# A change to a kernel

A Trainium2 kernel in Tile for eight cores. Each change is traced through the code before it is run; then its result is given, and at the end why.

## The inputs

From the reference program:

~~~python
D_MODEL = 2048
BATCH = 1
SEQ = 256
DEPTH = 1
CHUNK = 64
NORM_EPS = 1e-6
RWKV_HEAD_DIM = 64
RWKV_HEADS = D_MODEL // RWKV_HEAD_DIM
RWKV_DECAY_LORA = 96
RWKV_AAA_LORA = 96
RWKV_GATE_LORA = 256
RWKV_GN_EPS = 64e-5
GDN_HEAD_DIM = 128
GDN_HEADS = D_MODEL // GDN_HEAD_DIM
GDN_CONV = 4
D_FF = -(-8 * D_MODEL // (3 * 256)) * 256
RWKV_SPLITS = (D_MODEL, D_MODEL, D_MODEL, RWKV_DECAY_LORA, RWKV_AAA_LORA, RWKV_GATE_LORA)
RWKV_COLS = sum(RWKV_SPLITS)
IN_SPLITS = (RWKV_COLS, 3 * D_MODEL, D_MODEL, GDN_HEADS, GDN_HEADS, D_MODEL, D_MODEL)
IN_COLS = sum(IN_SPLITS)
kernel_name = 'hybrid_rwkv7_gdn_sandwich_block'
_drawn_inputs = setup_float32
def setup_float32(seed: int = 0) -> dict:
    key = jax.random.key(0)
    ks = jax.random.split(key, 26)
    L, D = DEPTH, D_MODEL
    nrm = lambda kk, shape, s: s * jax.random.normal(kk, shape, jnp.float32)
    gain = lambda kk, shape: 1.0 + nrm(kk, shape, 0.05)
    dt = jnp.exp(jax.random.uniform(ks[21], (L, GDN_HEADS), jnp.float32, math.log(1e-3), math.log(1e-1)))
    return {
        'x': nrm(ks[0], (BATCH, SEQ, D), 1.0),
        'norm_mix_pre': gain(ks[1], (L, D)),
        'norm_mix_post': gain(ks[2], (L, D)),
        'norm_ffn_pre': gain(ks[3], (L, D)),
        'norm_ffn_post': gain(ks[4], (L, D)),
        'w_in': nrm(ks[5], (L, D, IN_COLS), D ** -0.5),
        'rwkv_mix': jax.random.uniform(ks[6], (L, RWKV_COLS), jnp.float32),
        'rwkv_w0': jnp.linspace(-5.0, 1.0, D, dtype=jnp.float32)[None, :] + nrm(ks[7], (L, D), 0.1),
        'rwkv_w2': nrm(ks[8], (L, RWKV_DECAY_LORA, D), 0.1 * RWKV_DECAY_LORA ** -0.5),
        'rwkv_a0': nrm(ks[9], (L, D), 0.1),
        'rwkv_a2': nrm(ks[10], (L, RWKV_AAA_LORA, D), 0.1 * RWKV_AAA_LORA ** -0.5),
        'rwkv_g2': nrm(ks[11], (L, RWKV_GATE_LORA, D), RWKV_GATE_LORA ** -0.5),
        'rwkv_k_k': 0.85 + nrm(ks[12], (L, D), 0.05),
        'rwkv_k_a': gain(ks[13], (L, D)),
        'rwkv_r_k': nrm(ks[14], (L, RWKV_HEADS, RWKV_HEAD_DIM), 0.1),
        'rwkv_ln_w': gain(ks[15], (L, D)),
        'rwkv_ln_b': nrm(ks[16], (L, D), 0.02),
        'gdn_conv_w': nrm(ks[17], (L, GDN_CONV, 3 * D), GDN_CONV ** -0.5),
        'gdn_a_log': jnp.log(jax.random.uniform(ks[18], (L, GDN_HEADS), jnp.float32, 1.0, 16.0)),
        'gdn_dt_bias': dt + jnp.log(-jnp.expm1(-dt)),
        'gdn_norm_w': gain(ks[19], (L, GDN_HEAD_DIM)),
        'w_out': nrm(ks[20], (L, D, D), D ** -0.5),
        'ffn_w_gate': nrm(ks[22], (L, D, D_FF), D ** -0.5),
        'ffn_w_up': nrm(ks[23], (L, D, D_FF), D ** -0.5),
        'ffn_w_down': nrm(ks[24], (L, D_FF, D), D_FF ** -0.5),
    }
def setup_float32(seed=0):
    import zlib
    import numpy as np
    out = dict(_drawn_inputs(seed))
    spreads = {}
    factors = {'rwkv_w2': 8.0, 'rwkv_k_k': 4.411, 'rwkv_ln_b': 5.102}
    for name, (base, spread) in spreads.items():
        noise = np.random.default_rng([zlib.crc32(name.encode()), seed]).standard_normal(out[name].shape)
        drawn = base * np.exp(spread * noise) if base else spread * noise
        out[name] = jnp.asarray(drawn.astype(out[name].dtype))
    for name, factor in factors.items():
        out[name] = (out[name] * factor).astype(out[name].dtype)
    return out
def setup_inputs():
    return {k: jnp.asarray(v).astype(jnp.bfloat16) for k, v in setup_float32(0).items()}
~~~

## The kernel

This version passes the check below. Parts that the changes do not touch are left out, as marked.

~~~python
import numpy as np
import ml_dtypes
import concourse.bass as bass
from concourse import mybir
from concourse.kernels.custom_comms import mesh
BF = mybir.dt.bfloat16
F32 = mybir.dt.float32
U16 = mybir.dt.uint16
A = mybir.ActivationFunctionType
M = mybir.AluOpType
AXL = mybir.AxisListType
G8 = [list(range(8))]
AX = ("core_a", "core_b", "hbm")
D = 2048
KC = 16
CDEC = -0.5 * float(np.exp(-0.5))
def input_shard_spec():
    s = {}
    for n in ["rwkv_w0", "rwkv_a0", "rwkv_k_k", "rwkv_k_a", "rwkv_ln_w", "rwkv_ln_b",
              "gdn_a_log", "gdn_dt_bias", "norm_mix_post", "norm_ffn_post"]:
        s[n] = (None, AX)
    s["rwkv_r_k"] = (None, AX, None)
    for n in ["rwkv_w2", "rwkv_a2", "rwkv_g2", "w_out", "ffn_w_gate", "ffn_w_up", "ffn_w_down"]:
        s[n] = (None, None, AX)
    return s
# ... lines 26 to 45 left out
def kernel(tc, ins, outs):
    nc = tc.nc
    V, S, P, T = nc.vector, nc.scalar, nc.gpsimd, nc.tensor
    SP = nc.sync
# ... lines 50 to 53 left out
    with ExitStack() as es:
# ... lines 55 to 61 left out
        def proj_ps():
            return pj.tile([128, 512], F32, name="proj", tag="proj")
        def sc_ps(t=None):
            if t is None:
                t = "AB"[sc_ps.n % 2]
                sc_ps.n += 1
            return ps.tile([128, 512], F32, name="sc" + t, tag="sc" + t)
        sc_ps.n = 0
        def tr_ps():
            return pt.tile([128, 1024], BF, name="tr", tag="tr")
        def sm_ps():
            return pm.tile([128, 512], F32, name="sm", tag="sm")
        es_early = ExitStack()
        erl = es_early.enter_context(tc.sbuf_pool(name="early", bufs=1, side="right"))
        def eb(shape, dt, name, tag=None):
            return erl.tile(shape, dt, name=name, tag=tag or name)
        es_rec = ExitStack()
        cur = [es_rec.enter_context(tc.sbuf_pool(name="rec", bufs=1))]
        def sb(shape, dt, name, tag=None, bufs=None):
            return cur[0].tile(shape, dt, name=name, tag=tag or name, bufs=bufs)
        def fl(ap):
            n = len(ap.shape)
            if n == 3:
                return ap.rearrange("p a b -> p (a b)")
            if n == 4:
                return ap.rearrange("p a b c -> p (a b c)")
            return ap
        def run(*gens):
            gens = list(gens)
            while gens:
                for g in list(gens):
                    try:
                        next(g)
                    except StopIteration:
                        gens.remove(g)
        st_ = {}
        BG = []
        def pump(n=1):
            for _ in range(n):
                for g in list(BG):
                    if next(g, StopIteration) is StopIteration:
                        BG.remove(g)
        def chain(*gens):
            for g in gens:
                yield from g
# ... lines 107 to 109 left out
        mk = cp.tile([128, len(names), 128], BF, name="mk")
        idt = cp.tile([128, 128], BF, name="idt")
        ident = idt[:]
        x_tm = sb([128, 2, 2048], BF, "x_tm", tag="xm")
        rowsA = cp.tile([16, 128], BF, name="rowsA")
        neghalf = cp.tile([128, 16], F32, name="neghalf")
        epst = cp.tile([128, 1], F32, name="epst")
        ones1 = cp.tile([128, 1], BF, name="ones1")
        mf = cp.tile([128, 2, 128], F32, name="mf")
        rowsB = cp.tile([10, 128], BF, name="rowsB")
        rowm = cp.tile([1, 448], BF, name="rowm")
        mix3 = cp.tile([3, 256], BF, name="mix3")
        vec = cp.tile([128, 20], F32, name="vec")
        MK = {n: mk[:, i, :] for i, n in enumerate(names)}
        identf, trif = mf[:, 0, :], mf[:, 1, :]
        wlo = wp.tile([128, KC, 60], BF, name="wlo")
        xn = sb([128, KC, 256], BF, "xn")
        xss = sb([128, 2], F32, "xss")
        vecA = cp.tile([128, 16], F32, name="vecA")
        rowsC = cp.tile([21, 128], BF, name="rowsC")
        agb = cp.tile([128, 2, 2], BF, name="agb")
        cvr = cp.tile([4, 3, 256], BF, name="cvr")
# ... lines 132 to 134 left out
        rst = cp.tile([128, 4, 128], BF, name="rst")
        pq = eb([128, 3, 2, 259], BF, "pq")
        w13 = kp.tile([128, 3, 256], BF, name="w13")
        xt0 = kp.tile([128, 2048], BF, name="xt0")
        xo = kp.tile([128, 2, 256], BF, name="xo")
        RZ = [sb([128, 5, 4, 128], BF, "RZ%d" % g) for g in range(2)]
        def wtile(name):
            wtile.n += 1
            return wp.tile([128, KC, 256], BF, name=name, tag="w%d" % ((wtile.n - 1) % 7))
        wtile.n = 0
        def wload(name, c0, w=None):
            if w is None:
                w = wtile(name)
            SP.dma_start(out=w[:], in_=w_in[:, :, bass.ds(pid_s * 256 + c0, 256)])
            return w
        def rsq(src, n, scale, eps, name, dt=F32):
            t = sb([128, n], F32, name + "_t")
            V.tensor_scalar(t[:], src, scale, eps, M.mult, M.add)
            r = sb([128, n], dt, name + "_r")
            P.tensor_tensor(r[:], t[:], neghalf[:, 0:n], M.pow)
            return r
        def rsqA(src, n, scale, eps, name):
            t = sb([128, n], F32, name + "_t")
            S.activation(t[:], src, A.Sqrt, scale=scale, bias=eps)
            r = sb([128, n], F32, name + "_r")
            V.reciprocal(r[:], t[:])
            return r
# ... lines 162 to 164 left out
        with tc.manual_schedule():
# ... lines 166 to 171 left out
            actw = cp.tile([128, 1], F32, name="actw")
# ... lines 173 to 212 left out
            tps = [tr_ps(), pj.tile([128, 1024], BF, name="xtp", tag="proj"), pj.tile([128, 1024], BF, name="xtp", tag="proj"),
                   ps.tile([128, 1024], BF, name="xtp", tag="scA")]
# ... lines 215 to 246 left out
            MM = sb([128, 2, 4, 2, 2, 128], BF, "MM", tag="xm")
            MKT = MM[:, 0]
            MBT = MM[:, 1]
# ... lines 250 to 258 left out
        def proj_g(res, w, c0=0, m0=128, m1=128, c1=128, step=8):
            pp = proj_ps()
            res.append(pp)
            n = 0
            for m, (c, w_) in enumerate(((c0, m0), (c1, m1))):
                for k in range(KC):
                    T.matmul(pp[0:w_, m * 256:(m + 1) * 256], w[:, k, c:c + w_], xn[:, k, :], start=k == 0, stop=k == KC - 1)
                    n += 1
                    if n % step == 0:
                        yield
        def proj(w, c0=0, m0=128, m1=128, c1=128):
            res = []
            for _ in proj_g(res, w, c0, m0, m1, c1):
                pump()
            return res[0]
        def shiftmix(out, src, np_, mc, oc):
            S.activation(out[0:np_, :], src[0:np_, :], A.Identity, scale=oc[0:np_])
            V.scalar_tensor_tensor(out[0:np_, 1:256], src[0:np_, 0:255], mc[0:np_], out[0:np_, 1:256], M.mult, M.add)
        def shiftmix2(dst, src, i0, di):
            for j in range(2):
                S.activation(dst[:, j, :], src[:, j * 256:(j + 1) * 256], A.Identity, scale=omm[:, i0 + di * j:i0 + di * j + 1])
            for j in range(2):
                V.scalar_tensor_tensor(dst[:, j, 1:256], src[:, j * 256:j * 256 + 255], vec[:, i0 + di * j:i0 + di * j + 1], dst[:, j, 1:256], M.mult, M.add)
        def col(i, src=None):
            return (src or vec)[:, i:i + 1]
        es_lo.close()
        hwall = [kp.tile([128, 8, 256], BF, name="hwall%d" % c) for c in range(2)]
        mall = [kp.tile([128, 8, 256], BF, name="mall%d" % c) for c in range(2)]
        ssa = [kp.tile([128, 8, 1], F32, name="ssa%d" % c) for c in range(2)]
        ss2a = [kp.tile([128, 8, 1], F32, name="ss2a%d" % c) for c in range(2)]
# ... lines 289 to 291 left out
        def ag(dst, src, cc=cc, sems=sems_a):
            s_ = sems.pop(0)
            cc.remote_dma_broadcast_einops(dst, src, remote_sem=s_, repeat="R p f -> S p R f")
            cc.wait_inc(s_, 16, acquire=[dst])
        wk = wload("wk", 2048, wk_)
        w2a2 = wp.tile([96, 2, 256], BF, name="w2a2")
# ... lines 298 to 301 left out
        g2 = wp.tile([128, 2, 256], BF, name="g2")
        SP.dma_start(out=g2[:], in_=ins["rwkv_g2"][0].rearrange("(k p) c -> p k c", p=128))
        wz = wload("wz", 6592 + 6144)
        wga = wload("wga", 14816)
        wgb = wload("wgb", 14816 + 2048)
        be = sb([128, 2, 2], F32, "be")
        S.activation(be[:], ba[:, :, 0:2], A.Tanh, scale=0.5)
# ... lines 309 to 330 left out
        cvw = cp.tile([128, 24], F32, name="cvw")
        V.tensor_copy(cvw[:], trc[:, 0:24])
        dg = kp.tile([128, 24, 128], BF, name="dg", tag="dgx")
        def gproj(g, w):
            res = []
            yield from proj_g(res, w)
            S.activation(pq[:, g, :, 3:259], res[0][:].rearrange("p (h t) -> p h t", h=2), A.Identity)
            for i in range(g * 8, g * 8 + 8):
                V.tensor_scalar(dg[:, i, :], ident, cvw[:, i:i + 1], None, M.mult)
        def conv(g, nm):
            cps = sc_ps()
            for h in range(2):
                for tap in range(4):
                    T.matmul(cps[:, h * 256:(h + 1) * 256], dg[:, (g * 2 + h) * 4 + tap, :], pq[:, g, h, tap:tap + 256], start=tap == 0, stop=tap == 3)
            t_ = sb([128, 512], BF, "tsil", bufs=2)
            S.activation(t_[:], cps[:], A.Tanh, scale=0.5)
            s2 = eb([128, 2, 256], BF, "s2" + nm)
            V.scalar_tensor_tensor(fl(s2[:]), t_[:], 1.0, cps[:], M.add, M.mult)
            return s2
        run(gproj(1, wgk))
        k2 = conv(1, "k")
        run(gproj(0, wgq))
        q2 = conv(0, "q")
        trb = tr_ps()
# ... lines 355 to 364 left out
        omm = cp.tile([128, 20], F32, name="omm")
        V.tensor_scalar(omm[:], vec[:], -1.0, 1.0, M.mult, M.add)
        hv = cp.tile([128, 4], F32, name="hv")
        V.tensor_scalar(hv[:], vec[:, 0:4], 0.5, None, M.mult)
        nvec = cp.tile([128, 10], F32, name="nvec")
        V.tensor_scalar(nvec[:], vec[:, 0:10], -1.0, None, M.mult)
        blkrk = cp.tile([128, 2, 128], BF, name="blkrk")
# ... lines 372 to 417 left out
        S.activation(scl[:], scl[:], A.Exp, scale=CDEC)
        run(gproj(2, wgv))
        v2 = conv(2, "v")
        qh = sb([128, 2, 256], BF, "qh")
# ... lines 422 to 426 left out
        QK = sb([128, 4, 128], BF, "QK")
        Xb = sb([128, 4, 128], BF, "Xb")
        Kd = sb([128, 2, 128], BF, "Kd")
        def gdn_scores():
# ... lines 431 to 445 left out
            GB = sc_ps()
# ... lines 447 to 452 left out
            V.tensor_scalar(ngc[:], gc[:], -1.0, None, M.mult)
            dTi = st_["dTi"] = sb([128, 4, 128], BF, "dTi")
            for q in range(4):
                S.activation(dTi[:, q, :], GB[:, q * 128:(q + 1) * 128], A.Exp, bias=ngc[:, q:q + 1])
# ... lines 457 to 482 left out
            NT = sb([128, 4, 128], BF, "NT")
# ... lines 484 to 493 left out
        def gdn_tok():
            pqk = sc_ps()
            for c in range(2):
                for h in range(2):
                    q = c * 2 + h
                    cs = slice(c * 128, (c + 1) * 128)
                    T.matmul(pqk[:, q * 128:(q + 1) * 128], kh[:, h, cs], qh[:, h, cs], start=True, stop=True)
            dTi = st_["dTi"]
            V.tensor_tensor(fl(QK[:]), pqk[:], fl(dTi[:]), M.mult)
            yield
# ... lines 504 to 515 left out
        def levels(g):
            tg = "A" if g == 0 else "B"
            gs = slice(g * 4, g * 4 + 4)
            Tc, Yc = T0[:, gs, :], Y0[:, gs, :]
            for li, b in enumerate((2, 4, 8, 16, 32)):
                def half(ap, w):
                    return ap.rearrange("p (n w b) -> p n w b", w=2, b=b)[:, :, w, :]
                def half4(ap, w):
                    return ap.rearrange("p q (n w b) -> p q n w b", w=2, b=b)[:, :, :, w, :]
                def ps4(t):
                    return t[:, 0:256].rearrange("p (q n b) -> p q n b", q=4, b=b)
                R = RZ[g % 2][:, li]
                p1 = sc_ps(tg)
                for q in range(4):
                    T.matmul(p1[:, q * 64:(q + 1) * 64], Nn[:, g * 4 + q, :], half(Yc[:, q, :], 1), start=True, stop=True)
                V.copy_predicated(half4(R, 1), half(MK["u%d" % b], 1).unsqueeze(1).to_broadcast([128, 4, 64 // b, b]).bitcast(U16), ps4(p1))
                yield
                p3 = sc_ps(tg)
                for q in range(4):
                    T.matmul(p3[:, q * 64:(q + 1) * 64], Tc[:, q, :], half(R[:, q, :], 1), start=True, stop=True)
                p2 = sc_ps(tg)
                for q in range(4):
                    T.matmul(p2[:, q * 64:(q + 1) * 64], R[:, q, :], half(Tc[:, q, :], 0), start=True, stop=True)
                S.activation(half4(Yc, 1), ps4(p3), A.Identity)
                if g < 2:
                    S.activation(half4(Tc, 0), ps4(p2), A.Identity)
                else:
                    V.tensor_copy(half4(Tc, 0), ps4(p2))
                if g == 2:
                    P.tensor_copy(R, ident.unsqueeze(1).to_broadcast([128, 4, 128]))
                yield
            p1 = sc_ps(tg)
            for q in range(4):
                T.matmul(p1[0:64, q * 64:(q + 1) * 64], Nn[64:128, g * 4 + q, 0:64], Yc[64:128, q, 64:128], start=True, stop=True)
            R6 = sb([64, 4, 64], BF, "R6%d" % g)
            S.activation(fl(R6[:]), p1[0:64, 0:256], A.Identity)
            yield
            p3 = sc_ps(tg)
            for q in range(4):
                T.matmul(p3[0:64, q * 64:(q + 1) * 64], Tc[0:64, q, 0:64], R6[:, q, :], start=True, stop=True)
            V.tensor_copy(Yc[0:64, :, 64:128], p3[0:64, 0:256].rearrange("p (q t) -> p q t", q=4))
            yield
        run(gdn_scores())
        BG += [levels(2), gdn_tok()]
        pk = proj(wk)
        k_ = sb([128, 2, 256], BF, "k_")
# ... lines 562 to 570 left out
            S.activation(sqk[:, j, :], k_[:, j, :], A.Square, scale=col(KK + j))
        sm1 = sm_ps()
        for tt in range(2):
            for j in range(2):
                o = (tt * 2 + j) * 2
                T.matmul(sm1[:, o:o + 2], sqk[:, j, tt * 128:(tt + 1) * 128], MK["hind"][:, 0:2], start=True, stop=True)
        rn = rsq(sm1[:, 0:8], 8, 1.0, 1e-6, "rn", BF)
        rne = sb([128, 8, 64], BF, "rne")
        V.tensor_copy(rne[:], rn[:].unsqueeze(2).to_broadcast([128, 8, 64]))
        trc = tr_ps()
        T.transpose(trc[:, 0:21], rowsC[:], idt[0:21, 0:21])
        vecC = cp.tile([128, 21], F32, name="vecC")
        S.activation(vecC[:], trc[:, 0:21], A.Identity)
        LNW, LNB, GNW = 0, 2, 20
        wff = vecC[:, 4:20]
        rnb = sc_ps()
        for tt in range(2):
            for j in range(2):
                o = (tt * 2 + j) * 2
                T.matmul(rnb[:, (j * 2 + tt) * 128:(j * 2 + tt + 1) * 128], fl(rne[:, o:o + 2, :]), ident,
                         start=True, stop=True)
        kkh = sb([128, 4, 128], BF, "kkh")
        V.tensor_tensor(fl(kkh[:]), fl(kk_[:]), rnb[:], M.mult)
        RA = sb([128, 2, 2, 2, 128], BF, "RA")
        r4 = r_[:].rearrange("p j (c t) -> p (j c) t", c=2)
        RAv = RA[:].rearrange("p j c w t -> p (j c) w t")
        V.tensor_tensor(RAv[:, :, 1, :], kkh[:], ep[:, :, 0:128], M.mult)
        Bt_ = sb([128, 2, 2, 128], BF, "Bt_")
        Bv = Bt_[:].rearrange("p j c t -> p (j c) t")
        V.tensor_tensor(Bv, an[:].rearrange("p j (c t) -> p (j c) t", c=2), kkh[:], M.mult)
        V.tensor_tensor(Bv, Bv, em[:], M.mult)
        V.tensor_tensor(RAv[:, :, 0, :], r4, ep[:, :, 1:129], M.mult)
        kf = sb([128, 2, 256], BF, "kf")
        for j in range(2):
            S.activation(kf[:, j, :], an[:, j, :], A.Identity, scale=col(KA + j, nvec), bias=col(KA + j, omm))
        V.tensor_tensor(kf[:], kf[:], k_[:], M.mult)
        Kt_ = sb([128, 2, 2, 128], BF, "Kt_")
        V.tensor_tensor(Kt_[:].rearrange("p j c t -> p (j c) t"), kf[:].rearrange("p j (c t) -> p (j c) t", c=2), em[:], M.mult)
        q1 = sb([128, 2, 256], BF, "q1")
        V.tensor_tensor(q1[:], r_[:], kf[:], M.mult)
        pump(2)
        def mask_bc(i, n):
            return mk[:, i, :].unsqueeze(1).to_broadcast([128, n, 128]).bitcast(U16)
        iLE, iGT, iL1, iU1 = (names.index(n_) for n_ in ("le", "gt", "l1", "u1"))
        def hsel(t, c, h2):
            return t[:, c * 4:c * 4 + 4, :].rearrange("p (j h) t -> p h j t", h=2)[:, h2]
        def scores(c, tg):
            for h2 in range(2):
                hp = slice(h2 * 64, h2 * 64 + 64)
                pn = sc_ps(tg)
                for j in range(2):
                    T.matmul(pn[:, j * 128:(j + 1) * 128], RA[hp, j, c, 1, :], Bt_[hp, j, c, :], start=True, stop=True)
                pb = sc_ps(tg)
                for j in range(2):
                    T.matmul(pb[:, j * 256:(j + 1) * 256], Bt_[hp, j, c, :], RA[hp, j, c, :, :].rearrange("p w t -> p (w t)"), start=True, stop=True)
                yield
                pn4 = pn[:, 0:256].rearrange("p (j t) -> p j t", j=2)
                V.copy_predicated(hsel(Nn, c, h2), mask_bc(iGT, 2), pn4)
                V.copy_predicated(hsel(T0, c, h2), mask_bc(iL1, 2), pn4)
                pb4 = pb[:].rearrange("p (j w t) -> p j w t", j=2, w=2)
                V.copy_predicated(hsel(Y0, c, h2), mask_bc(iU1, 2), pb4[:, :, 1, :])
                V.copy_predicated(MBT[:, :, c, 0, :].rearrange("p (j h) t -> p h j t", h=2)[:, h2], mask_bc(iLE, 2), pb4[:, :, 0, :])
        def scores_k(c, tg):
            for h2 in range(2):
                hp = slice(h2 * 64, h2 * 64 + 64)
                pkk = sc_ps(tg)
                for j in range(2):
                    T.matmul(pkk[:, j * 256:(j + 1) * 256], Kt_[hp, j, c, :], RA[hp, j, c, :, :].rearrange("p w t -> p (w t)"), start=True, stop=True)
                yield
                for j in range(2):
                    V.copy_predicated(MKT[:, j * 2 + h2, c, :, :].rearrange("p w t -> p (w t)"), mk[:, iLE:iLE + 2, :].rearrange("p w t -> p (w t)").bitcast(U16),
                                      pkk[:, j * 256:(j + 1) * 256])
        def vside():
            res = []
            yield from proj_g(res, wv)
            pv = res[0]
            v_ = sb([128, 2, 256], BF, "v_")
            shiftmix2(v_, pv[:], MIX + 2, 3)
            tv = tr_ps()
            for c in range(2):
                for j in range(2):
                    T.transpose(tv[:, (c * 2 + j) * 128:(c * 2 + j + 1) * 128], v_[:, j, c * 128:(c + 1) * 128], ident)
            Vt = st_["Vt"] = sb([128, 2, 256], BF, "Vt")
            S.activation(fl(Vt[:]), tv[:, 0:512], A.Identity)
            yield
            tk = tr_ps()
            for i, t_ in enumerate((Kt_, Bt_)):
                for j in range(2):
                    T.transpose(tk[:, (i * 2 + j) * 128:(i * 2 + j + 1) * 128], t_[:, j, 0, :], ident)
            KBt = st_["KBt"] = sb([128, 2, 256], BF, "KBt")
            S.activation(fl(KBt[:]), tk[:, 0:512], A.Identity)
            yield
            bo = sc_ps("B")
            for j in range(2):
                T.matmul(bo[:, j * 256:(j + 1) * 256], blkrk[:, j, :], q1[:, j, :], start=True, stop=True)
            bv = st_["bv"] = sb([128, 512], BF, "bv")
            V.tensor_tensor(bv[:], bo[:], fl(v_[:]), M.mult)
            for j in range(2):
                S.activation(bv[:, j * 256:(j + 1) * 256], bv[:, j * 256:(j + 1) * 256], A.Identity, bias=col(LNB + j, vecC))
            ogp = sc_ps("B")
            for j in range(2):
                for k in range(2):
                    T.matmul(ogp[:, j * 256:(j + 1) * 256], g2[:, k, j * 128:(j + 1) * 128], sg[:, k, :], start=k == 0, stop=k == 1)
            og = st_["og"] = sb([128, 2, 256], BF, "og")
            S.activation(fl(og[:]), ogp[:], A.Identity)
        ya = sb([128, 2, 256], BF, "ya")
        S0p = sb([128, 2, 128], BF, "S0p")
        z2 = sb([128, 2, 256], BF, "z2")
        def gate_g(w, nm, dst, c):
            pp = proj_ps()
            for m in range(2):
                for k in range(KC):
                    T.matmul(pp[:, m * 128:(m + 1) * 128], w[:, k, m * 128:(m + 1) * 128], xn[:, k, c * 128:(c + 1) * 128], start=k == 0, stop=k == KC - 1)
                    if k % 8 == 7 and (m, k) != (1, KC - 1):
                        yield
            t_ = sb([128, 2, 128], BF, "tg" + nm, tag="tsil", bufs=2)
            S.activation(fl(t_[:]), pp[:, 0:256], A.Tanh, scale=0.5)
            cs = slice(c * 128, (c + 1) * 128)
            src = pp[:, 0:256].rearrange("p (j t) -> p j t", j=2) if nm == "z" else dst[:, :, cs]
            V.scalar_tensor_tensor(dst[:, :, cs], t_[:], 1.0, src, M.add, M.mult)
            yield
        def gate(w, nm, dst, c):
            run(gate_g(w, nm, dst, c))
        def rw_x(c):
            xp = sc_ps("A")
            for j in range(2):
                if c == 1:
                    T.matmul(xp[:, j * 128:(j + 1) * 128], RA[:, j, 1, 1, :], S0p[:, j, :], start=True, stop=False, skip_group_check=True)
                for h2 in range(2):
                    h = j * 2 + h2
                    T.matmul(xp[:, h * 64:(h + 1) * 64], MKT[:, h, c, 1, :], Vt[:, c, h * 64:(h + 1) * 64], start=c == 0, stop=True, skip_group_check=True)
            Xs = st_["Xs%d" % c] = sb([128, 256], BF, "Xs", bufs=2)
            S.activation(Xs[:], xp[:, 0:256], A.Identity)
            yield
        def rw_out(c):
            Xs = st_["Xs%d" % c]
            tg = "AB"[c]
            up = sc_ps(tg)
            yp = sc_ps(tg)
            for j in range(2):
                if c == 1:
                    T.matmul(yp[:, j * 128:(j + 1) * 128], RA[:, j, 1, 0, :], S0p[:, j, :], start=j == 0, stop=False, skip_group_check=True)
                for h2 in range(2):
                    h = j * 2 + h2
                    hs = slice(h * 64, (h + 1) * 64)
                    T.matmul(yp[:, hs], MKT[:, h, c, 0, :], Vt[:, c, hs], start=c == 0 and h == 0, stop=False, skip_group_check=True)
            for h in range(4):
                T.matmul(up[:, h * 64:(h + 1) * 64], Y0[:, c * 4 + h, :], Xs[:, h * 64:(h + 1) * 64], start=True, stop=True)
            U_ = sb([128, 256], BF, "U_", bufs=2)
            S.activation(U_[:], up[:, 0:256], A.Identity)
            yield
            for h in range(4):
                hs = slice(h * 64, (h + 1) * 64)
                T.matmul(yp[:, hs], MBT[:, h, c, 0, :], U_[:, hs], start=False, stop=True, skip_group_check=True)
            bs = sb([128, 4, 6], F32, "bs", bufs=2)
            st = sb([128, 4, 2], F32, "st", bufs=2)
            for h in range(4):
                V.bn_stats(bs[:, h, :], yp[:, h * 64:(h + 1) * 64])
            for h in range(4):
                V.bn_aggr(st[:, h, :], bs[:, h, :])
            rs = rsq(st[:, :, 1], 4, 1.0, 64e-5, "gn%d" % c)
            yc = sb([128, 4, 64], F32, "yc")
            V.tensor_tensor(yc[:], yp[:, 0:256].rearrange("p (h t) -> p h t", h=4), st[:, :, 0:1].to_broadcast([128, 4, 64]), M.subtract)
            if c == 0:
                sps = sc_ps(tg)
                for j in range(2):
                    js = slice(j * 128, (j + 1) * 128)
                    T.matmul(sps[:, js], KBt[:, 0, js], Vt[:, 0, js], start=True, stop=False)
                    T.matmul(sps[:, js], KBt[:, 1, js], U_[:, js], start=False, stop=True)
                for j in range(2):
                    V.scalar_tensor_tensor(S0p[:, j, :], sps[:, j * 128:(j + 1) * 128], scl[:, j:j + 1], MK["blk"], M.mult, M.mult)
            yield
            yn = sb([128, 4, 64], BF, "yn", bufs=2)
            V.tensor_tensor(yn[:], yc[:], rs[:].unsqueeze(2).to_broadcast([128, 4, 64]), M.mult)
            yield
            ty = tr_ps()
            for j in range(2):
                T.transpose(ty[:, j * 128:(j + 1) * 128], fl(yn[:])[:, j * 128:(j + 1) * 128], ident)
            cs = slice(c * 128, (c + 1) * 128)
            V.tensor_tensor(ya[:, :, cs], ty[:, 0:256].rearrange("p (j t) -> p j t", j=2), og[:, :, cs], M.mult)
            V.tensor_tensor(mx[:, c], ya[:, :, cs], yb[:, :, cs], M.add)
            yield
        Sg = sb([128, 2, 128], BF, "Sg")
        mx = kp.tile([128, 2, 2, 128], BF, name="mx")
        hgn = cp.tile([128, 1], F32, name="hgn")
        V.tensor_scalar(hgn[:], vecC[:, GNW:GNW + 1], 0.5, None, M.mult)
        yb = sb([128, 2, 256], BF, "yb")
        def gd_out(c):
            if c == 0:
                Xc = Xb[:, 0:2, :]
            else:
                wps = sc_ps("BA"[c])
                for h in range(2):
                    T.matmul(wps[:, h * 128:(h + 1) * 128], kh[:, h, 128:256], Sg[:, h, :], start=True, stop=True)
                for h in range(2):
                    T.matmul(wps[:, 256 + h * 128:256 + (h + 1) * 128], qh[:, h, 128:256], Sg[:, h, :], start=True, stop=True)
                X1 = sb([128, 2, 128], BF, "X1")
                for h in range(2):
                    V.scalar_tensor_tensor(X1[:, h, :], wps[:, h * 128:(h + 1) * 128], nbeg[:, h:h + 1], Xb[:, 2 + h, :], M.mult, M.add)
                o1b = sb([128, 2, 128], F32, "o1b")
                for h in range(2):
                    S.activation(o1b[:, h, :], wps[:, 256 + h * 128:256 + (h + 1) * 128], A.Identity, scale=egc[:, 2 + h:3 + h])
                Xc = X1[:]
                yield
            up = sc_ps("BA"[c])
            for h in range(2):
                T.matmul(up[:, h * 128:(h + 1) * 128], Y0[:, 8 + c * 2 + h, :], Xc[:, h, :], start=True, stop=True)
            Ug = sb([128, 2, 128], BF, "Ug", bufs=2)
            V.tensor_copy(fl(Ug[:]), up[:, 0:256])
            yield
            if c == 0:
                sgp = sc_ps("BA"[c])
                for h in range(2):
                    T.matmul(sgp[:, h * 128:(h + 1) * 128], Kd[:, h, :], Ug[:, h, :], start=True, stop=True)
                S.activation(fl(Sg[:]), sgp[:, 0:256], A.Identity)
            op = sc_ps("BA"[c])
            for h in range(2):
                T.matmul(op[:, h * 128:(h + 1) * 128], QK[:, c * 2 + h, :], Ug[:, h, :], start=True, stop=True)
            O = sb([128, 2, 128], F32, "O", bufs=2)
            if c == 0:
                V.tensor_copy(fl(O[:]), op[:, 0:256])
            else:
                V.tensor_tensor(fl(O[:]), op[:, 0:256], fl(o1b[:]), M.add)
            oss = sb([128, 2], F32, "oss", bufs=2)
            jk = sb([128, 128], BF, "jk")
            for h in range(2):
                S.activation(jk[:], O[:, h, :], A.Square, accum_out=oss[:, h:h + 1])
            yield
            ro = rsq(oss[:], 2, 1.0 / 128, 1e-6, "ro%d" % c)
            yield
            On = sb([128, 2, 128], BF, "On", bufs=2)
            for h in range(2):
                V.tensor_scalar(On[:, h, :], O[:, h, :], ro[:, h:h + 1], None, M.mult)
            yield
            to = tr_ps()
            for h in range(2):
                T.transpose(to[:, h * 128:(h + 1) * 128], On[:, h, :], ident)
            cs = slice(c * 128, (c + 1) * 128)
            S.activation(yb[:, :, cs], to[:, 0:256].rearrange("p (h t) -> p h t", h=2), A.Identity, scale=hgn[:])
            yield
        wo = wp.tile([128, KC, 256], BF, name="wo", tag="w2")
        SP.dma_start(out=wo[:], in_=ins["w_out"][0].rearrange("(k p) c -> p k c", p=128))
        SP.dma_start(out=xt0[:], in_=ins["x"][0, 0:128, :])
        fg, fu = (ins[n_][0].rearrange("(k p) c -> p k c", p=128) for n_ in ("ffn_w_gate", "ffn_w_up"))
        def wslot(nm, i):
            return wp.tile([128, KC, 256], BF, name=nm, tag="w%d" % i)
        G0, U0, G1_ = wslot("G0", 3), wslot("U0", 4), wslot("G1", 5)
        SP.dma_start(out=G0[:], in_=fg[:, :, 0:256])
        SP.dma_start(out=U0[:], in_=fu[:, :, 0:256])
        SP.dma_start(out=G1_[:], in_=fg[:, :, 256:512])
        def wsel(i, m, k):
            if i < 4:
                return ((G0, U0), (G1_, U1))[i // 2][m][:, k, i % 2 * 128:i % 2 * 128 + 128]
            return (W4 if i == 4 else W5)[:, k, m * 128:(m + 1) * 128]
        fd = ins["ffn_w_down"][0].rearrange("(r q) c -> r q c", r=8)
        def fold(c):
            cs = slice(c * 128, (c + 1) * 128)
            bvc = bv[:].rearrange("p (j t) -> p j t", j=2)[:, :, cs]
            V.tensor_tensor(bvc, bvc, og[:, :, cs], M.mult)
            for j in range(2):
                S.activation(og[:, j, cs], og[:, j, cs], A.Identity, scale=col(LNW + j, vecC))
            V.tensor_tensor(yb[:, :, cs], yb[:, :, cs], z2[:, :, cs], M.mult)
            V.tensor_tensor(yb[:, :, cs], yb[:, :, cs], bvc, M.add)
            yield
        ywb = kp.tile([128, 256], BF, name="ywb")
        htm = kp.tile([128, 2, 256], F32, name="htm")
        jk2 = kp.tile([128, 256], BF, name="jk2")
        def wout(c):
            yop = proj_ps()
            for k in range(KC):
                T.matmul(yop[:, 0:256], mall[c][:, k // 2, (k % 2) * 128:(k % 2 + 1) * 128], wo[:, k, :], start=k == 0, stop=k == KC - 1)
                if k % 4 == 3 and k < KC - 1:
                    yield
            ssl = kp.tile([128, 1], F32, name="ssl%d" % c)
            S.activation(jk2[:], yop[:, 0:256], A.Square, accum_out=ssl[:])
            ag(ssa[c][:], ssl[:])
            if c == 0:
                V.tensor_tensor(ywb[:], yop[:, 0:256], w13[:, 0, :], M.mult)
                ag(hwall[0][:], ywb[:])
            V.tensor_tensor(htm[:, c, :], yop[:, 0:256], w13[:, 0, :], M.mult)
            yield
        def send_mx(c):
            ag(mall[c][:], fl(mx[:, c]))
        run(scores(0, "A"), *BG)
        BG.clear()
        es_early.close()
        late = es.enter_context(tc.sbuf_pool(name="late", bufs=1, side="right", reuse_waits="tile"))
        U1 = late.tile([128, KC, 256], BF, name="U1")
        W4 = late.tile([128, KC, 256], BF, name="W4")
        W5 = late.tile([128, KC, 128], BF, name="W5")
        SP.dma_start(out=U1[:], in_=fu[:, :, 256:512])
        SP.dma_start(out=W4[:, :, 0:128], in_=fg[:, :, 512:640])
        SP.dma_start(out=W4[:, :, 128:256], in_=fu[:, :, 512:640])
        SP.dma_start(out=W5[:, :, 0:64], in_=fg[:, :, 640:704])
        SP.dma_start(out=W5[:, :, 64:128], in_=fu[:, :, 640:704])
        run(levels(0))
        run(vside(), scores_k(0, "B"))
        Vt, KBt, bv, og = (st_[n] for n in ("Vt", "KBt", "bv", "og"))
        run(rw_x(0))
        gate(wz, "z", z2, 0)
        run(gd_out(0))
        gate(wga, "a", og, 0)
        gate(wgb, "b", z2, 0)
        run(fold(0))
        run(rw_out(0))
        gate(wz, "z", z2, 1)
        hx0 = kp.tile([128, KC, 128], BF, name="hx0", tag="dgx")
        dra = kp.tile([128, 128], BF, name="dra")
        def total(src, nm, eps):
            t_ = sb([128, 1], F32, nm)
            V.tensor_reduce(t_[:], src[:].rearrange("p r t -> p t r"), AXL.X, M.add)
            if eps is None:
                return rsqA(t_[:], 1, 1.0 / D, epst[:, 0:1], nm + "r")
            return rsq(t_[:], 1, 1.0 / D, eps, nm + "r")
        def bcast(r):
            bp = sm_ps()
            T.matmul(bp[:, 0:128], r[:, 0:1].to_broadcast([128, 128]), identf, start=True, stop=True)
            return bp
        ra = [None, None]
        def h_mm(b):
            hp = sc_ps("A")
            for kk in range(4):
                k = b * 4 + kk
                T.matmul(hp[:, kk * 128:(kk + 1) * 128], xt0[:, k * 128:(k + 1) * 128], ident, start=True, stop=False)
                T.matmul(hp[:, kk * 128:(kk + 1) * 128], hwall[0][:, k // 2, (k % 2) * 128:(k % 2 + 1) * 128], dra[:], start=False, stop=True)
            if b % 2 == 0:
                V.tensor_tensor(hx0[:, b * 4:b * 4 + 4, :], hp[:].rearrange("p (k t) -> p k t", k=4),
                                wff[:, b * 4:b * 4 + 4].unsqueeze(2).to_broadcast([128, 4, 128]), M.mult)
            else:
                for kk in range(4):
                    S.activation(hx0[:, b * 4 + kk, :], hp[:, kk * 128:(kk + 1) * 128], A.Identity, scale=wff[:, b * 4 + kk:b * 4 + kk + 1])
        def resid(c):
            V.scalar_tensor_tensor(htm[:, c, :], htm[:, c, :], ra[c][:, 0:1], xo[:, c, :], M.mult, M.add)
            s2 = sb([128, 1], F32, "s2_%d" % c)
            S.activation(jk2[:], htm[:, c, :], A.Square, accum_out=s2[:, 0:1])
            ag(ss2a[c][:], s2[:])
        def hsend1():
            V.tensor_tensor(hwt[:], htm[:, 1, :], w13[:, 2, :], M.mult)
            th_ = tr_ps()
            for j in range(2):
                T.transpose(th_[:, j * 128:(j + 1) * 128], hwt[:, j * 128:(j + 1) * 128], ident)
            V.tensor_copy(fl(hw1[:]), th_[:, 0:256])
            ag(hwall[1][:], fl(hw1[:]))
        def ffn_h0():
            fp = st_["fp1"] = proj_ps()
            h_mm(0)
            for b in range(4):
                if b < 3:
                    h_mm(b + 1)
                if b == 1:
                    resid(0)
                for k in range(b * 4, b * 4 + 4):
                    for ii in range(2):
                        for m in range(2):
                            T.matmul(fp[:, (ii * 2 + m) * 128:(ii * 2 + m + 1) * 128], (G0, U0)[m][:, k, ii * 128:(ii + 1) * 128], hx0[:, k, :],
                                     start=k == 0 and ii == 0 and m == 0, stop=k == KC - 1, skip_group_check=True)
                    if k % 2 == 1:
                        yield
        rbb = [kp.tile([128, 128], F32, name="rbb%d" % c) for c in range(2)]
        def norm2(c):
            r2 = total(ss2a[c], "rb%d" % c, 1e-6)
            bp = bcast(r2)
            V.tensor_copy(rbb[c][:], bp[:, 0:128])
        def ffn_mm(c, i0, i1, fp, o=0):
            for ii, i in enumerate(range(i0, i1), o):
                for m in range(2 if i < 5 else 1):
                    for k in range(KC):
                        T.matmul(fp[:, (ii * 2 + m) * 128:(ii * 2 + m + 1) * 128], wsel(i, m, k),
                                 hx0[:, k, :] if c == 0 else hwall[1][:, k // 2, (k % 2) * 128:(k % 2 + 1) * 128],
                                 start=k == 0, stop=k == KC - 1)
                        if k % 8 == 7:
                            yield
        E_ = mybir.EngineType
        with tc.manual_schedule(engines={E_.PE, E_.DVE, E_.Activation, E_.Pool}):
            send_mx(0)
            side = chain(scores(1, "B"), levels(1), rw_out(1))
            side2 = chain(gd_out(1), scores_k(1, "A"), rw_x(1), fold(1))
            def both(g, *sides, n=None):
                while n is None or n > 0:
                    if next(g, side) is side:
                        return
                    for s_ in sides:
                        next(s_, None)
                    n = n and n - 1
            both(gate_g(wga, "a", og, 1), side)
            w0_ = wout(0)
            both(w0_, n=2)
            next(side)
            both(w0_)
            gb = gate_g(wgb, "b", z2, 1)
            both(gb, side, side2, n=1)
            ra[0] = total(ssa[0], "ra0", 4e-6)
            V.tensor_scalar(dra[:], ident, ra[0][:, 0:1], None, M.mult)
            both(gb, side, side2)
            both(ffn_h0(), side, side2)
            fp2 = proj_ps()
            t2 = ffn_mm(0, 2, 3, fp2)
            both(t2, side, side2, n=2)
            norm2(0)
            both(t2, side, side2)
            both(ffn_mm(0, 3, 4, fp2, 1), side, side2)
            run(side2)
            run(side)
            send_mx(1)
        fp1 = st_["fp1"]
        es_rec.close()
        cur[0] = es.enter_context(tc.sbuf_pool(name="post", bufs=1, reuse_waits="tile"))
        ss3a = [sb([128, 8, 1], F32, "ss3a%d" % c) for c in range(2)]
        hpc = [sb([128, 8, 4, 128], BF, "hpc%d" % c) for c in range(2)]
        hpd = [sb([128, 8, 2, 128], BF, "hpd%d" % c) for c in range(2)]
        oall = [sb([128, 8, 256], BF, "oall%d" % c) for c in range(2)]
        hw1 = sb([128, 2, 128], BF, "hw1")
        hwt = sb([128, 256], BF, "hwt")
        hid = [sb([128, 6, 128], BF, "hid%d" % c) for c in range(2)]
        wdA = sb([128, 8, 4, 256], BF, "wdA")
        wdB = sb([128, 8, 2, 256], BF, "wdB")
        def ffn_act(c, i0, i1, fp):
            gu = sb([128, 2, 2, 128], BF, "gu", bufs=2)
            gth = sb([128, 2, 128], BF, "gth", bufs=2)
            nf = min(i1, 5) - i0
            V.tensor_tensor(gu[:, 0:nf], fp[:, 0:nf * 256].rearrange("p (i m t) -> p i m t", m=2, t=128),
                            rbb[c][:].unsqueeze(1).unsqueeze(1).to_broadcast([128, nf, 2, 128]), M.mult)
            if i1 == 6:
                o = nf * 256
                V.tensor_tensor(gu[0:64, 1, 0, :], fp[0:64, o:o + 128], rbb[c][0:64, :], M.mult)
                V.tensor_tensor(gu[0:64, 1, 1, :], fp[64:128, o:o + 128], rbb[c][64:128, :], M.mult)
            def act(pp_, a, b):
                S.activation(gth[0:pp_, a:b], gu[0:pp_, a:b, 0, :], A.Tanh, scale=0.5)
                V.scalar_tensor_tensor(gth[0:pp_, a:b], gth[0:pp_, a:b], 1.0, gu[0:pp_, a:b, 0, :], M.add, M.mult)
                V.tensor_tensor(hid[c][0:pp_, i0 + a:i0 + b, :], gth[0:pp_, a:b], gu[0:pp_, a:b, 1, :], M.mult)
            act(128, 0, nf)
            if i1 == 6:
                act(64, 1, 2)
        def down_mm(c):
            dp = sc_ps()
            seq = [(r, i) for i in range(5) for r in range(8)] + [(r, 5) for r in range(8)]
            for n_, (r, i) in enumerate(seq):
                np_ = 128 if i < 5 else 64
                hh, wd_, ii = (hpc[c], wdA, i) if i < 4 else (hpd[c], wdB, i - 4)
                T.matmul(dp[:, 0:256], hh[0:np_, r, ii, :], wd_[0:np_, r, ii, :], start=n_ == 0, stop=n_ == len(seq) - 1)
            return dp
        def down_ss(c, dp):
            s3 = sb([128, 1], F32, "s3_%d" % c)
            S.activation(jk2[:], dp[:, 0:256], A.Square, accum_out=s3[:, 0:1])
            ag(ss3a[c][:], s3[:], cc2, sems_b)
        def fin(c, dp):
            r3 = total(ss3a[c], "r3%d" % c, None)
            ot = sb([128, 256], F32, "ot%d" % c)
            oo = sb([128, 256], BF, "oo%d" % c)
            V.scalar_tensor_tensor(ot[:], dp[:, 0:256], r3[:, 0:1], w13[:, 1, :], M.mult, M.mult)
            V.tensor_tensor(oo[:], ot[:], htm[:, c, :], M.add)
            ag(oall[c][:], oo[:], cc2, sems_b)
            SP.dma_start(out=outs[0][0, c * 128:(c + 1) * 128, :].rearrange("p (r c) -> p r c", r=8), in_=oall[c][:])
        def hsend(c, part):
            if part == 0:
                ag(hpc[c][:].rearrange("p r i t -> p r (i t)"), fl(hid[c][:, 0:4, :]), cc2, sems_b)
            else:
                ag(hpd[c][:].rearrange("p r i t -> p r (i t)"), fl(hid[c][:, 4:6, :]), cc2, sems_b)
        with tc.manual_schedule(engines={E_.PE, E_.DVE, E_.Activation, E_.Pool}):
            for c in range(2):
                V.memset(hid[c][64:128, 5, :], 0.0)
            ffn_act(0, 0, 2, fp1)
            run(wout(1))
            ra[1] = total(ssa[1], "ra1", 4e-6)
            resid(1)
            fp3 = proj_ps()
            run(ffn_mm(0, 4, 5, fp3))
            hsend1()
            P.memset(wdA[0:1, :, 0, 0:1], 0.0)
            P.memset(wdB[0:1, 0, :, 0:1], 0.0)
            ffn_act(0, 2, 4, fp2)
            es_cc.close()
            sh = [t[:] for l in (ss3a, hpc, hpd, oall) for t in l]
            with tc.collective(replica_groups=G8, shared_outs=sh, sems=8) as cc2:
                sems_b = list(cc2.sems)
                for r in range(8):
                    SP.dma_start(out=wdA[:, r, :, :], in_=fd[r, 0:512, :].rearrange("(i p) c -> p i c", p=128))
                SP.dma_start(out=wdB[:, :, 0, :], in_=fd[:, 512:640, :].rearrange("r p c -> p r c"))
                SP.dma_start(out=wdB[0:64, :, 1, :], in_=fd[:, 640:704, :].rearrange("r p c -> p r c"))
                run(ffn_mm(0, 5, 6, fp3, 1))
                hsend(0, 0)
                fp1 = proj_ps()
                run(ffn_mm(1, 0, 2, fp1))
                ffn_act(0, 4, 6, fp3)
                hsend(0, 1)
                norm2(1)
                fp2 = proj_ps()
                run(ffn_mm(1, 2, 4, fp2))
                ffn_act(1, 0, 2, fp1)
                fp3 = proj_ps()
                run(ffn_mm(1, 4, 6, fp3))
                ffn_act(1, 2, 4, fp2)
                hsend(1, 0)
                d0 = down_mm(0)
                ffn_act(1, 4, 6, fp3)
                hsend(1, 1)
                down_ss(0, d0)
                d1 = down_mm(1)
                fin(0, d0)
                down_ss(1, d1)
                fin(1, d1)
~~~

## The check

Each version is built for the chip and then run in the instruction-level simulator with its race detector on. The run must end, and the outputs must be finite and agree with the reference within bounds. A version can fail by a data race, a semaphore race, a deadlock, NaN or inf, wrong values, a read of memory that it has not written, or a refusal by the build. The simulator fills memory that was never written with NaN and refuses most reads of bytes that still belong to an earlier tile. Tile gives a tile its slot at its first write; tiles of one tag take their slots in the order in which the code first writes them, while other ready work may be reordered; a deadlock over slots is found when the kernel is built. The race detector takes semaphore waits and drains, with what follows from them, as order. Queue order serves between TensorE's matmuls and transposes, except in the row-tile case below; on another engine it does not order a compute instruction's write after an earlier compute instruction's read, whatever the distance. It also counts as data races, when nothing orders them, two engines on one PSUM bank and 32-partition quadrant, reads included; two matmuls from different row tiles of one tiling mode into one bank and quadrant; and two Pool instructions in which different Q7 cores both read or both write the same 16 partitions, the cores being counted from each operand's start partition. A wait on an engine's compute instruction covers its earlier compute instructions. Most reads of SBUF or PSUM bytes last written under another tensor's name are refused, padding included.

## Change 1, to the kernel above

~~~diff
--- before.py
+++ after.py
@@ -742,7 +742,10 @@
             yield
             yn = sb([128, 4, 64], BF, "yn", bufs=2)
             V.tensor_tensor(yn[:], yc[:], rs[:].unsqueeze(2).to_broadcast([128, 4, 64]), M.mult)
-            yield
+            st_["yn%d" % c] = yn
+            yield
+        def rw_fin(c):
+            yn = st_["yn%d" % c]
             ty = tr_ps()
             for j in range(2):
                 T.transpose(ty[:, j * 128:(j + 1) * 128], fl(yn[:])[:, j * 128:(j + 1) * 128], ident)
@@ -873,7 +876,10 @@
         gate(wgb, "b", z2, 0)
         run(fold(0))
         run(rw_out(0))
-        gate(wz, "z", z2, 1)
+        run(rw_fin(0))
+        side = chain(scores(1, "B"), levels(1), rw_out(1))
+        for _ in range(6):
+            next(side)
         hx0 = kp.tile([128, KC, 128], BF, name="hx0", tag="dgx")
         dra = kp.tile([128, 128], BF, name="dra")
         def total(src, nm, eps):
@@ -912,13 +918,14 @@
             V.tensor_copy(fl(hw1[:]), th_[:, 0:256])
             ag(hwall[1][:], fl(hw1[:]))
         def ffn_h0():
+            h_mm(0)
+            h_mm(1)
+            resid(0)
+            yield
             fp = st_["fp1"] = proj_ps()
-            h_mm(0)
             for b in range(4):
-                if b < 3:
+                if b in (1, 2):
                     h_mm(b + 1)
-                if b == 1:
-                    resid(0)
                 for k in range(b * 4, b * 4 + 4):
                     for ii in range(2):
                         for m in range(2):
@@ -943,8 +950,7 @@
         E_ = mybir.EngineType
         with tc.manual_schedule(engines={E_.PE, E_.DVE, E_.Activation, E_.Pool}):
             send_mx(0)
-            side = chain(scores(1, "B"), levels(1), rw_out(1))
-            side2 = chain(gd_out(1), scores_k(1, "A"), rw_x(1), fold(1))
+            side2 = chain(scores_k(1, "A"), rw_x(1), gd_out(1))
             def both(g, *sides, n=None):
                 while n is None or n > 0:
                     if next(g, side) is side:
@@ -952,26 +958,35 @@
                     for s_ in sides:
                         next(s_, None)
                     n = n and n - 1
-            both(gate_g(wga, "a", og, 1), side)
+            both(gate_g(wz, "z", z2, 1), side)
             w0_ = wout(0)
-            both(w0_, n=2)
-            next(side)
+            both(w0_, side2, n=1)
+            both(w0_, side, n=1)
+            both(w0_, side2, n=1)
             both(w0_)
-            gb = gate_g(wgb, "b", z2, 1)
-            both(gb, side, side2, n=1)
+            ga = gate_g(wga, "a", og, 1)
+            both(ga, side, side2, n=1)
             ra[0] = total(ssa[0], "ra0", 4e-6)
             V.tensor_scalar(dra[:], ident, ra[0][:, 0:1], None, M.mult)
+            both(ga, side, side2)
+            gb = gate_g(wgb, "b", z2, 1)
+            both(gb, side, side2, n=2)
+            fh = ffn_h0()
+            both(fh, side, side2, n=1)
             both(gb, side, side2)
-            both(ffn_h0(), side, side2)
+            run(side2)
+            run(side)
+            run(fold(1))
+            both(fh, n=1)
+            run(rw_fin(1))
+            send_mx(1)
+            both(fh, side, side2)
             fp2 = proj_ps()
             t2 = ffn_mm(0, 2, 3, fp2)
-            both(t2, side, side2, n=2)
+            both(t2, side, side2, n=1)
             norm2(0)
             both(t2, side, side2)
             both(ffn_mm(0, 3, 4, fp2, 1), side, side2)
-            run(side2)
-            run(side)
-            send_mx(1)
         fp1 = st_["fp1"]
         es_rec.close()
         cur[0] = es.enter_context(tc.sbuf_pool(name="post", bufs=1, reuse_waits="tile"))
~~~

### Trace

1. Hunks in the diff's order.
 - `rw_out` now ends after `yn` and stores it in `st_`. The transpose into tag "tr", `ya` and `mx` move to `rw_fin(c)`.
 - The unscheduled middle drops `gate(wz, "z", z2, 1)`. It runs `rw_fin(0)`, creates `side` there and takes six steps (tag "scB"; Nn, T0, Y0, MBT at c=1; RZ[1]).
 - `ffn_h0` opens with `h_mm(0)`, `h_mm(1)`, `resid(0)` and a yield before `proj_ps()`; `h_mm` 2 and 3 stay in the loop.
 - `side2` becomes scores_k, rw_x, gd_out, and fold leaves it.
 - The interleave is rewritten: the z gate comes first, `wout(0)` next, gates a and b later. fold, `rw_fin(1)` and `send_mx(1)` come inside `ffn_h0`, and `norm2(0)` one step earlier.

2. Steps of `side`. `scores` yields twice. `levels` yields 5*2 + 2 = 12 times. `rw_out` now yields three times (after U_, after yc, after yn). Body 1 is scores h2=0. Body 3 finishes scores and does li=0 up to its first yield. Body 6 ends li=1. Body 13 is R6, 14 the last p3, 15 the head of `rw_out(1)`, and 17 writes yn. The six steps before the manual region therefore end on a levels boundary with p3 and p2 already read.

3. Steps of `side2`. `scores_k` takes 1 and 2. Body 3 writes the last pkk into MKT and runs `rw_x(1)`. `gd_out(1)` yields six times, bodies 4 to 9, body 9 writing `yb[:, :, 128:256]`.

4. Does `rw_out(1)` find `st_["Xs1"]`? `gate_g` yields 4 times (three inside the loops, one at the end).
 - `both(gate_g(wz...), side)`: side 7 to 10.
 - `wout(0)` yields at k=3, 7, 11 and at its end: side2 1, side 11, side2 2, then its last part with no sides.
 - `ga`, n=1: side 12, side2 3, so Xs1 exists. The rest of `ga`: side 13, 14, 15 with side2 4, 5, 6.
 - Body 15 reads Xs1, MKT at c=1 and `MBT` (scores, body 3 at the latest). All were traced before. Closed by body 3 of side2.

5. The rest of the count. `gb`, n=2: side 16, 17 and side2 7, 8. `both(fh, side, side2, n=1)`: side finds its end, which `next(s_, None)` absorbs, and side2 does body 9. `run(side2)` and `run(side)` then end at once through `StopIteration`. `yn1` is stored in body 17, before `rw_fin(1)` reads it.

6. Operand order of the tail. Gate "z" at c=1 writes z2[:, :, 128:256] before gate "b" reads it as `dst[:, :, cs]`; gate "a" has multiplied og before `gb` begins. `run(fold(1))` follows the end of `gb` and of side2, so bv, og, z2 and yb at c=1 are complete. `rw_fin(1)` then reads the scaled og and the summed yb, and `send_mx(1)` follows the write of `mx[:, 1]`. For c=0 the order is `run(fold(0))`, `run(rw_out(0))`, `run(rw_fin(0))`. The arithmetic is unchanged.

7. `ffn_h0`. The first step traces `h_mm(0)` and `h_mm(1)` after `dra` and after `ag(hwall[0][:], ywb[:])`. In the loop b=0 reads hx0 blocks 0-3, b=1 adds block group 2, b=2 adds group 3, and b=3 adds nothing. Each group is written once and before its matmuls. `resid(0)` needs ra[0] and htm[:, 0], both earlier. `st_["fp1"]` is set in the second step, before `fp1 = st_["fp1"]`. The clearing start is still only k=0, ii=0, m=0, so the four groups sharing fp1's bank keep the bit rule: the Trainium skill's PSUM page says one clear per bank, with disjoint columns of later groups overwriting. `rw_fin(1)` interleaves on the "tr" bank, not on this one.

8. Is there a slot cycle in PSUM? In "scA" the only tile alive over a yield is pkk of `scores_k`, during `wout(0)`, which takes no sc tile. When fh starts, side2 stands after body 8, and gd_out at c=1 reads wps, up and op before each yield. `h_mm` reads hp in the same call, and h_mm 2 and 3 come after side2 is done. In "scB" only side writes here, at most two tiles at once as before. In "proj", pp of z, yop, ga and gb follow one another, and fp1 is taken only after `gb` has read its pp; fp1 and fp2 then live on as before. "tr" and "sm" tiles are read where they are written.

9. Could the six unscheduled steps block? Tag "scB" is written in code order, after `gd_out(0)`. The trace order itself never needs more than two tiles there, and RZ[1] and T0[4:8] have no other user in that stretch. No cycle arises.

10. Weight slots: gate "a" at c=1 now comes after `wout(0)`, which needs `wo` in tag "w2". If wga had "w2", the load of wo would wait for gate a, and gate a sits behind wout on TensorE. The tag is `(wtile.n - 1) % 7`. The printed names give six loads of 256 columns ahead of the gates (wgk, wgq, wgv, wk, wv and the one for r_), so wz, wga, wgb would take w6, w0, w1. The allocations of the first ones lie in left-out lines, so this is a count from names. It agrees with wo, G0, U0, G1 taking w2 to w5.

11. Broadcasts. Pops of `sems_a` were mx0, ssa0, hwall0, ss2a0, mx1, then the c=1 three. They still are: `resid(0)` in fh's first step precedes `send_mx(1)`. Every `ag` has its own semaphore and one wait of 16, and each core sends before it waits, in one order on all cores, so an engine held at `wait_inc` is released by peers. The engine of `wait_inc` is not shown, but this argument covers any of them.

12. Engine rules and races. No new operand form appears. VectorE inputs moved in `rw_fin` start at partition 0 and take one PSUM input (ty). Row tiles: scores h2=0 and h2=1 use separate tiles, and a slot returns only after its VectorE reader, so no two row tiles meet in one bank. The writes and reads moved are all on tracked tiles: yn has bufs=2, and jk2 and htm keep their orders. Pool work is still `pow` from partition 0, each core on its own partitions.

13. Lifetimes. mx, mall, hx0, rbb and htm are in kp. ra[0], s2_0 and yn are in rec and are last read before `es_rec.close()` in trace order. `norm2(0)` one step earlier still follows `ag(ss2a[0]...)`, with at least the rest of fh between them.

14. Weighing. No fault was met. The riskiest new access is `rw_out(1)` reading Xs1 and MKT at side body 15, closed by `both(ga, side, side2, n=1)`, which runs side2 body 3 first. The remaining doubt is the left-out weight tag of wga and the unseen buffer counts; a slot deadlock would be the likeliest alternative. The forecast is a pass.

Verdict before the run: it passes the check (chance of passing: 84 in 100).

### Result

The version passed the check.

## Why change 1 passed

A near version read memory that it had not written, or went out of bounds:

~~~text
concourse.bass_interp.WorkerFailure: Worker process crashed during simulation: 1 (exit code 1), 2 (exit code 1), 3 (exit code 1), 4 (exit code 1), 5 (exit code 1), 6 (exit code 1), 7 (exit code 1), 8 (exit code 1)
Worker 1 raised RuntimeError: Attempt to read data for sbuf tensor yb_977 (id: 136) accessed memory that's uninitialized
(The other workers' errors are in this exception's `raised`, and on stderr.)
~~~

From that version to this one:

~~~diff
--- before.py
+++ after.py
@@ -743,5 +743,8 @@
             yn = sb([128, 4, 64], BF, "yn", bufs=2)
             V.tensor_tensor(yn[:], yc[:], rs[:].unsqueeze(2).to_broadcast([128, 4, 64]), M.mult)
-            yield
+            st_["yn%d" % c] = yn
+            yield
+        def rw_fin(c):
+            yn = st_["yn%d" % c]
             ty = tr_ps()
             for j in range(2):
@@ -874,4 +877,5 @@
         run(fold(0))
         run(rw_out(0))
+        run(rw_fin(0))
         side = chain(scores(1, "B"), levels(1), rw_out(1))
         for _ in range(6):
@@ -947,5 +951,5 @@
         with tc.manual_schedule(engines={E_.PE, E_.DVE, E_.Activation, E_.Pool}):
             send_mx(0)
-            side2 = chain(scores_k(1, "A"), rw_x(1), gd_out(1), fold(1))
+            side2 = chain(scores_k(1, "A"), rw_x(1), gd_out(1))
             def both(g, *sides, n=None):
                 while n is None or n > 0:
@@ -971,4 +975,10 @@
             both(fh, side, side2, n=1)
             both(gb, side, side2)
+            run(side2)
+            run(side)
+            run(fold(1))
+            both(fh, n=1)
+            run(rw_fin(1))
+            send_mx(1)
             both(fh, side, side2)
             fp2 = proj_ps()
@@ -978,7 +988,4 @@
             both(t2, side, side2)
             both(ffn_mm(0, 3, 4, fp2, 1), side, side2)
-            run(side2)
-            run(side)
-            send_mx(1)
         fp1 = st_["fp1"]
         es_rec.close()
~~~

Tile orders accesses as the code traces them, so a read traced before its write gets no wait; the near run shows where this could break. There `rw_out(1)` still ended with `V.tensor_tensor(mx[:, c], ya[:, :, cs], yb[:, :, cs], M.add)`. Recounted, that tail was `side` body 18, reached in `both(fh, side, side2, n=1)`. `both` steps `side` before `side2`, and only then did `side2` body 9, the last of `gd_out(1)`, write `yb[:, :, cs]` for c=1; `fold(1)` came later still. Only the c=0 half had been written, hence "sbuf tensor yb_977 ... uninitialized". The message does not name the reader, but `yb` has only two, and `fold(1)` is traced after that write, so it is the add.

The passing version ends `rw_out` at `st_["yn%d" % c] = yn` and moves the reader to `rw_fin`. `run(side2)`, `run(side)`, `run(fold(1))` and only then `run(rw_fin(1))` and `send_mx(1)` follow, so the read is traced after every write of `yb`, whatever the step counts.

The kernel before the change had the same tail but a different chain: `gd_out(1)` opened `side2`, so `yb` was written at body 6 and folded at body 10, inside `ffn_h0`, while the tail was `side` body 18, in `t2`. The deciding rule comes from the code and the checker's message.

On a chip. No chip run of this version is shown, and a pass in the simulator leaves that open.

The trace in hindsight. The forecast was right. Step 6 decided it: `run(fold(1))` after `side2`, then `rw_fin(1)`. The counts in steps 2 to 5 recompute. Step 4 is false in "Body 15 reads Xs1, MKT at c=1 and `MBT`" as to `MBT`: `rw_out(1)` reads it after its first yield, in body 16, which is still after `scores` wrote it. Step 8 is short in "during `wout(0)`": the second pkk lives until `side2` body 3, in the first round of `ga`, which takes no sc tile either.

Step 14 misplaced the risk in "The riskiest new access is `rw_out(1)` reading Xs1 and MKT": Xs1 comes with `side2` body 3, beside `side` body 12, and is read at body 15, three rounds later; the near run broke on `yb`. Step 11 is false in "an engine held at `wait_inc`": by default it executes nothing and holds no engine; later accesses of the acquired buffer wait.

Step 10 rested on left-out allocations. The pass settles that no slot cycle arises in this build, but not the tags it guessed.

To carry over. When a generator's tail is split off or two interleaved generators are regrouped, count the step at which each buffer shared between them is written and read, including which generator goes first within a round.
